# A change to a kernel

A Trainium2 kernel in Tile. Each change is traced through the code before it is run; then its result is given, and at the end why.

## The inputs

From the reference program:

~~~python
D_MODEL = 1024
BATCH = 1
SEQ = 512
DEPTH = 1
DEC_BATCH = 8
DEC_SEQ = 1
PAST_LEN = 1024
PAGE_SIZE = 128
D_MIX = D_MODEL
D_A = D_MIX // 2
D_B = D_MIX - D_A
H_A = 4
DV_A = D_A // H_A
DK_A = DV_A // 2
GATE_RANK = 16
GATE_TEMP = 16.0
GLA_CHUNK = 64
H_B = 8
HD_B = D_B // H_B
DILATED_GROUPS = ((128, 1), (512, 4), (2048, 16))
WINDOW = 2048
ATTN_BLOCK = 128
N_BUCKETS = 32
MAX_EXACT = 16
MAX_DISTANCE = 2048
LN_EPS = 1e-5
RMS_EPS = 1e-6
DEEPNORM_ALPHA = (2.0 * DEPTH) ** 0.25
DEEPNORM_BETA = (8.0 * DEPTH) ** -0.25
SPLITS = (H_A * DK_A, H_A * DK_A, D_A, GATE_RANK, D_A, D_B, D_B, D_B, D_B)
D_IN = 256 + 256 + 512 + 16 + 512 + 512 + 512 + 512 + 512
kernel_name = "hymba_gla_dilated_swa_deepnorm_step"
F32 = jnp.float32
_drawn_inputs = setup_inputs
def setup_inputs(seed: int = 0) -> dict:
    key = jax.random.key(seed)
    ks = jax.random.split(key, 14)
    w_past = min(WINDOW, PAST_LEN)
    x_prompt = jax.random.normal(ks[0], (BATCH, SEQ, D_MODEL), F32)
    x_sample = jax.random.normal(ks[1], (DEC_BATCH, DEC_SEQ, D_MODEL), F32)
    state_gla = 0.5 * jax.random.normal(ks[2], (DEPTH, DEC_BATCH, H_A, DK_A, DV_A), F32)
    cache_k_win = jax.random.normal(ks[3], (DEPTH, DEC_BATCH, w_past, H_B, HD_B), F32)
    cache_v_win = jax.random.normal(ks[4], (DEPTH, DEC_BATCH, w_past, H_B, HD_B), F32)
    col_scale = np.ones((D_IN,), np.float32)
    offs = np.cumsum((0,) + SPLITS)
    col_scale[offs[2]:offs[3]] = DEEPNORM_BETA
    col_scale[offs[7]:offs[8]] = DEEPNORM_BETA
    w_in = jax.random.normal(ks[5], (DEPTH, D_MODEL, D_IN), F32) * (D_MODEL ** -0.5) * jnp.asarray(col_scale)
    w_alpha2 = jax.random.normal(ks[6], (DEPTH, GATE_RANK, H_A * DK_A), F32) * (GATE_RANK ** -0.5)
    b_alpha = 0.1 * jax.random.normal(ks[7], (DEPTH, H_A * DK_A), F32)
    gla_norm_g = 1.0 + 0.02 * jax.random.normal(ks[8], (DEPTH, DV_A), F32)
    w_out = jax.random.normal(ks[9], (DEPTH, D_MIX, D_MODEL), F32) * (D_MIX ** -0.5) * DEEPNORM_BETA
    ln_g = 1.0 + 0.02 * jax.random.normal(ks[10], (DEPTH, D_MODEL), F32)
    ln_b = 0.02 * jax.random.normal(ks[11], (DEPTH, D_MODEL), F32)
    rel_bias = 0.5 * jax.random.normal(ks[12], (N_BUCKETS, H_B), F32)
    return {"x_prompt": x_prompt, "x_sample": x_sample, "state_gla": state_gla,
            "cache_k_win": cache_k_win, "cache_v_win": cache_v_win,
            "w_in": w_in, "w_alpha2": w_alpha2, "b_alpha": b_alpha, "gla_norm_g": gla_norm_g,
            "w_out": w_out, "ln_g": ln_g, "ln_b": ln_b, "rel_bias": rel_bias}
def setup_inputs(seed=0):
    import zlib
    import numpy as np
    out = dict(_drawn_inputs(seed))
    spreads = {}
    factors = {'cache_k_win': 3.086, 'gla_norm_g': 8.0, 'ln_g': 2.857, 'ln_b': 2.83, 'rel_bias': 5.071}
    for name, (base, spread) in spreads.items():
        noise = np.random.default_rng([zlib.crc32(name.encode()), seed]).standard_normal(out[name].shape)
        drawn = base * np.exp(spread * noise) if base else spread * noise
        out[name] = __import__('jax').numpy.asarray(drawn.astype(out[name].dtype))
    for name, factor in factors.items():
        out[name] = (out[name] * factor).astype(out[name].dtype)
    return out
~~~

## The kernel

This version passes the check below. Parts that the changes do not touch are left out, as marked.

~~~python
import math
from collections import defaultdict
from contextlib import ExitStack
import numpy as np
import concourse.bass as bass
import concourse.tile as tile
from concourse import mybir
from concourse._compat import with_exitstack
F32 = mybir.dt.float32
F32R = mybir.dt.float32r
I32 = mybir.dt.int32
BF16 = mybir.dt.bfloat16
# ... lines 13 to 16 left out
P = 128
DM = 1024
KT = DM // P
NP = 512
NB = 8
NT = NP + NB
TW = (NP // 2 + NB, NP // 2)
TS = (slice(0, TW[0]), slice(TW[0], NT))
TT = NP // P
Q0, QN = (0, P, TW[0], TW[0] + P), (P, P + NB, P, P)
HA, HB = 4, 8
GW = 256
ALPHA = 2.0 ** 0.25
LN_EPS = 1e-5
RMS_EPS = 1e-6
LEVELS = (32, 16, 8, 4, 2, 1)
CH = 64
NC = NP // CH
NEG = -1.0e30
OFF = dict(qa=0, ka=256, va=512, za=1024, ga=1040, qb=1552, kb=2064, vb=2576, gb=3088)
D_IN = 3600
C_ID = 0
C_ONE = 128
C_BLK = 129
C_E2 = 131
C_PN = 259
C_LN = 291
C_AV = 355
C_SG = 419
C_W = 547
C_M = len(LEVELS) * 32 + CH
T_P = 640
T_R = 23
# ... lines 50 to 55 stand in the diff
    sv=5,
    pt=4,
    t2=3, st=3,
    pr=6,
    t1=5, ob=4,
    m=6)
BANKS = dict(d=3, s=3, t=2)
FROM_POOL = 2500.0
TO_PE, FROM_PE, OTHER, AFTER_DMA, WITHIN = 600.0, 250.0, 150.0, 500.0, 120.0
LATE = 1600.0
SWITCH = 105
PIECE = 256
SPARE = 800.0
class Op:
    made = 0
    def __init__(self, eng, fn, args, kw):
        self.eng, self.fn, self.args, self.kw = eng, fn, args, kw
        Op.made += 1
        aps = [x for x in args if isinstance(x, bass.AP)]
        extra = [x for x in kw.values() if isinstance(x, bass.AP)]
        self.writes, self.reads = [aps[0]], aps[1:] + [x for k, x in kw.items() if isinstance(x, bass.AP) and k != "accum_out"]
        if "accum_out" in kw:
            self.writes.append(kw["accum_out"])
        if fn == "tensor_tensor_reduce":
            self.writes.append(self.reads.pop())
        n = max(size(x) for x in aps + extra)
        psum = any(x.tensor.space == bass.MemoryType.PSUM for x in aps)
        self.mode = None
        self.port = eng.name == "POOL" or (eng.name == "DVE" and len(aps) + len(extra) > 1 and not psum and n > 64)
        if fn == "dma_start":
            c = 640 if eng.name == "SP" else 100
# ... lines 87 to 129 left out
class Need:
    def __init__(self, tag, name, shape, dt=F32, spare=0):
        self.tags, self.name, self.shape, self.dt, self.spare = (tag,) if isinstance(tag, str) else tag, name, shape, dt, spare
# ... lines 133 to 300 left out
def trunk(ctx: ExitStack, tc: tile.TileContext, xT, xp, xs, state, ck, cv, w_in, wab, gnorm,
          w_out, ln_g, ln_b, rel_bias, c_f, c_m, c_t,
# ... lines 303 to 307 left out
    T, V, S, G, D = (plan.engines[n] for n in ("PE", "DVE", "ACT", "POOL", "SP"))
# ... lines 309 to 319 left out
    def cst(name, shape, dt=F32):
        return const.tile(shape, dt, name=name)
    def rsqrt(o, x, scale, eps, between=None):
        t = yield Need("m", "newton", [P, size(x)])
        t = t[:x.ap[0][1]]
        yield V.tensor_scalar(x, x, scale, eps, op0=ALU.mult, op1=ALU.add)
        yield S.activation(o, x, AF.Ln)
        yield S.activation(o, o, AF.Exp, scale=-0.5)
        if between:
            add(between, 5)
            yield S.activation(t, o, AF.Square)
            yield S.mul(t, t, x)
            yield S.activation(t, t, AF.Copy, scale=-0.5, bias=1.5)
            yield S.mul(o, o, t)
        else:
            yield V.tensor_tensor(t, o, o, op=ALU.mult)
            yield V.tensor_tensor(t, t, x, op=ALU.mult)
            yield V.tensor_scalar(x, o, -0.5, None, op0=ALU.mult)
            yield V.scalar_tensor_tensor(o, t, -3.0, x, op0=ALU.add, op1=ALU.mult)
        free(t)
    def copy(o, x):
        return V.tensor_copy(o, x), S.copy(o, x)
    def split(raw, hi, lo):
        yield S.copy(hi, raw)
        yield V.tensor_tensor(lo, raw, hi.bitcast(F32), op=ALU.subtract)
    cf = cst("cf", [P, C_E2])
    ident = cf[:, C_ID:C_ID + P]
    one = cf[:, C_ONE:C_ONE + 1]
    blk = cf[:, C_BLK:C_BLK + 2]
    cm_w = cst("cm", [P, C_M // 4], I32)
    cm = cm_w.bitcast(U8)[:, :len(LEVELS) * 32].rearrange("p (l t) -> p l t", t=32)
# ... lines 351 to 357 stand in the diff
    el = cst("el", [P, 2, NC])
    ssq, rmss = cst("ssq", [P, TT * HA]), cst("rmss", [P, TT * HA])
# ... lines 360 to 366 stand in the diff
    tabr = dram.tile([HB, T_R, T_P], F32, name="tabr")
    vad = dram.tile([NB, 512], F32, name="vad")
    qsd = dram.tile([NB, 512], F32, name="qsd")
    psd_s = dram.tile([64, 256], F32, name="psd_s")
    B = {}
    def make(key, need, n=1):
        B[key] = yield need
        if n > 1:
            plan.share(B[key], n)
        mark(key)
    class Group:
        def __init__(self, src, c0, name, width):
            self.src, self.c0, self.name, self.w = src, c0, name, width
            self.parts = width // P
            self.kk = KT // self.parts
            self.n = KT if width == P else 512 // width
            self.hi, self.lo, self.tiles = [], [], []
        def at(self, k):
            return At(self.name, k // self.n + 1)
        def load(self, i):
            raw = yield Need("r", f"raw{i}_{self.name}", [P, self.kk, self.w])
            k = (i * self.kk + KT // 2 * (self.src is w_out)) % KT
            rows = self.src[k * P:(k + self.kk) * P, self.c0:self.c0 + self.w]
            yield D.dma_start(raw, rows.rearrange("(k p) n -> p k n", p=P))
            raws.append((self, i, raw))
            mark("raw")
        def part(self, name):
            tags = ("w",)
            if self.src is w_out:
                tags += ("sv",) * (plan.marks["sample"] == 2) + ("pt",) * (plan.marks["ob1"] == 4) + ("g",)
            return (yield Need(tags, name + self.name, [P, self.kk, self.w], F32R, spare=tags[-1] == "g"))
# ... lines 398 to 428 left out
    zw = plan.alloc(Need("t1", "zw", [P, KT, 32]))
    wz = plan.alloc(Need("t1", "wz", [P, 256]))
    one16 = cst("one16", [P, 1])
# ... lines 432 to 441 left out
    def first_loads():
        za = w_in[:, OFF["za"]:OFF["za"] + 16].rearrange("(k p) n -> p k n", p=P)
        for n, a, *b in FIRST:
            if n == "x":
# ... lines 446 to 448 left out
                yield D.dma_start(xraw[a // 2][:, a % 2, c], xT[a * P:(a + 1) * P, c])
            else:
                if a % 4 == 0:
                    ka_raw.append((yield Need("r", f"raw_ka{a}", [P, 4, GW])))
                rows = w_in[a * P:b[0] * P, OFF["ka"]:OFF["ka"] + GW]
                yield D.dma_start(ka_raw[a // 4][:, a % 4:a % 4 + b[0] - a, :], rows.rearrange("(k p) n -> p k n", p=P))
            mark("first")
        yield D.dma_start(zw[:, :, :16], za)
        mark("zw")
        yield D.dma_start(cf, c_f[:, :C_E2])
        add(weight_loads(), 3)
        B["rb_raw"] = yield Need("t1", "rb_raw", [64, NB, HB])
        for i in range(2):
            yield D.dma_start(B["rb_raw"][i * 32:i * 32 + 32], rel_bias[:, None, :].to_broadcast([32, NB, HB]))
        yield D.dma_start(cm_w, c_m)
        mark("const")
        yield D.dma_start(gn, gnorm)
    ka_hl = []
    def first_splits():
        for j, (n, a, *b) in enumerate(FIRST):
            yield At("first", j + 1)
            if n == "x":
                c = b[0] if b else slice(0, NT)
                if a % 2 == 0 and c.start == 0:
                    for l in (xh, xl):
                        y = yield Need("g", f"xx{a}", [P, 2, NT], F32R)
                        xt.append(y)
                        l += [y[:, 0, :], y[:, 1, :]]
                yield from split(xraw[a // 2][:, a % 2, c], xh[a][:, c], xl[a][:, c])
                mark("xs")
            else:
                if a % 4 == 0:
                    hl = []
                    for x in ("hi", "lo"):
                        hl.append((yield Need("w", f"{x}_ka{a}", [P, 4, GW], F32R)))
                    ka_hl.append(hl)
                    for i in range(2):
                        g = groups[f"ka{i}"]
                        for l, y in zip((g.hi, g.lo), hl):
                            l += [y[:, k, i * P:i * P + P] for k in range(4)]
                r = slice(a % 4, a % 4 + b[0] - a)
                yield from split(ka_raw[a // 4][:, r, :], *(y[:, r, :] for y in ka_hl[a // 4]))
                for _ in range(a, b[0]):
                    mark("kas")
                if b[0] % 4 == 0:
# ... lines 494 to 500 stand in the diff
        yield V.tensor_tensor(rb[32:64], raw[32:], rb[32:64].bitcast(F32), op=ALU.subtract)
        free(raw)
        mark("rb")
        for key, shape in (("ks0", [P, 2, NP]), ("ks1", [P, 2, NP]), ("near", [P, 2, 8, 64])):
            B[key] = yield Need("g", key, shape)
            yield G.memset(B[key], 0.0)
            mark("zero_" + key)
    def three(ps, k, pairs):
        for i, (l, r) in enumerate(pairs):
            yield T.matmul(ps, l, r, start=k == 0 and i == 0, stop=k == KT - 1 and i == 2)
    def halves(k, u, g):
        h, l = xh[k][:, TS[u]], xl[k][:, TS[u]]
        return (g.hi[k], h), (g.hi[k], l), (g.lo[k], h)
    def feature(g, evac):
        yield At(g.name)
        for u in range(2):
            ps = yield bank("d", f"ps_{g.name}{u}")
            for k in range(KT):
                yield from three(ps[:, :TW[u]], k, halves(k, u, g))
            add(evac(ps, u), 2)
        g.done(0)
    def token(g, evac_f, evac):
        for f in range(2):
            fs = slice(f * P, f * P + P)
            ps = yield bank("d", f"ps_{g.name}f{f}")
            for k in range(KT):
                yield g.at(k)
                h, l = xh[k][:, TS[0]], xl[k][:, TS[0]]
                yield from three(ps[:, :TW[0]], k, ((g.hi[k][:, fs], h), (g.hi[k][:, fs], l), (g.lo[k][:, fs], h)))
            add(evac_f(ps, f), 2)
        for t in (2, 3):
            ps = yield bank("d", f"ps_{g.name}{t}")
            ts = slice(NB + t * P, NB + t * P + P)
# ... lines 534 to 538 left out
    def turn(ps):
        f = yield Need("t1", "feat", [P, GW])
# ... lines 541 to 543 left out
        for t in range(2):
            yield T.transpose(o[:, t * P:t * P + P], f[:, t * P:t * P + P], ident)
        return o, f
    def sample_rows(x, rows):
        ps = yield bank("t", "ps_rows")
        yield T.transpose(ps[:32, :P], x.rearrange("p m b -> p (m b)"), ident)
        yield copy(rows, ps[:32, :P])
        free(ps)
    def by_tile(x, n=4):
        return bass.AP(tensor=x.tensor, offset=x.offset, ap=[[P, n], [n * P, NB], [1, P]])
# ... lines 554 to 566 left out
    def dense():
        for _ in range(N_WARM):
            yield T.matmul(warm_ps, warm[:, :P], warm, start=True, stop=True)
# ... lines 570 to 585 left out
        yield Batch(T.matmul(pz[j * 32:j * 32 + 32, :QN[j]], zw[:, k, :], xraw[k // 2][:, k % 2, Q0[j]:Q0[j] + QN[j]],
                             start=k == 0, stop=k == KT - 1, skip_group_check=True)
# ... lines 588 to 624 left out
    def gate_decay(pz):
        zT = yield Need("t1", "zT", [P, QN[1]])
        yield At("const")
        yield V.tensor_reduce(one16, ident.rearrange("p (j r) -> p j r", r=32)[:, :, 16], axis=AX.X, op=ALU.add)
# ... lines 629 to 631 left out
        la = yield Need("g", "la", [P, 2 * NP + 2 * NB])
# ... lines 633 to 636 left out
        yield Batch(T.matmul(zp[j][:, m * QN[1]:m * QN[1] + QN[j]], wz[j * 32:j * 32 + 32, m * P:m * P + P], zT[j * 32:j * 32 + 32, :QN[j]],
                             start=m == 0, stop=m == 1, skip_group_check=True) for m in range(2) for j in range(TT))
# ... lines 639 to 644 left out
        for j in (0, 1, 4, 2, 3):
            z, o, to = parts_[j]
# ... lines 647 to 649 left out
            yield V.scalar_tensor_tensor(to, z, 0.0, o, op0=ALU.min, op1=ALU.subtract)
# ... lines 651 to 655 left out
            for m in range(2):
                yield V.tensor_tensor_scan(bv[:, m, j * P:j * P + P], keep, lv[:, m, j * P:j * P + P], 0.0, ALU.mult, ALU.add)
        free(zp[1], la)
        mark("b")
    def bias_table():
        yield At("const")
        tab = dram.tile([HB, T_P], F32, name="tab")
        raw = yield Need("g", "ct_raw", [66, T_D])
        yield D.dma_start(raw, c_t[:, :T_D])
# ... lines 665 to 667 left out
        tsb = yield Need("g", "tsb", [HB, T_P])
        yield V.memset(tsb[:, T_D:], NEG)
        yield At("rb")
        pt = yield bank("t", "ps_tab")
        yield T.matmul(pt[:HB, :T_D], rb[:, 0, :], ct, start=True, stop=True)
        yield copy(tsb[:, :T_D], pt[:HB, :T_D])
        free(pt)
        yield D.dma_start(tab, tsb)
        free(ct, tsb)
        yield D.dma_start(tabr, tab[:, None, :].to_broadcast([HB, T_R, T_P]))
        mark("tab")
    def gla_levels():
# ... lines 680 to 685 left out
        for li, h in enumerate(LEVELS):
# ... lines 687 to 689 left out
            yield V.tensor_tensor(d.rearrange("p (w x) -> p w x", x=2 * h), bv,
                                  bv[:, :, h - 1:h].to_broadcast([P, 2 * W, 2 * h]), op=ALU.subtract)
# ... lines 692 to 701 left out
            yield V.tensor_tensor(qs.rearrange("p m (w h) -> p m w h", h=h), qv[:, :, :, 1, :], dv[:, :, :, 1, :], op=ALU.mult)
            if h > 1:
                yield V.tensor_tensor(ks.rearrange("p m (w u h) -> p m w u h", u=2, h=h)[:, :, :, 0, :],
                                      kv[:, :, :, 0, :], dv[:, :, :, 0, :], op=ALU.mult)
# ... lines 706 to 716 left out
        for h2 in range(2):
            yield V.copy_predicated(B["near"][:, h2], cm_d[:, None, :].to_broadcast([P, 8, CH]),
                                    dg.rearrange("p (c u) -> p c u", u=2)[:, :, h2:h2 + 1].to_broadcast([P, 8, CH]))
        mark("att")
    def gla_level(made):
        w = 32
        ps = yield Pair(*(bank("s", f"ps_l{made[0][1]}{h2}") for h2 in range(2)))
        yield Batch(T.matmul(ps[h2][j * 64:j * 64 + 64, (i * 8 + c * 2 + m) * w:(i * 8 + c * 2 + m) * w + w],
# ... lines 725 to 729 left out
        for h2 in range(2):
            for i, (li, h, _, _) in enumerate(made):
                x = ps[h2][:, i * 8 * w:(i + 1) * 8 * w].rearrange("p (c w) -> p c w", w=w)
                o = B["near"][:, h2].rearrange("p c (w u h) -> p c w u h", u=2, h=h)[:, :, :, 1, :]
                mk = cm[:, li, :].rearrange("p (w h) -> p w h", h=h)[:, None].to_broadcast([P, 8, 32 // h, h])
# ... lines 735 to 737 left out
    def gla_diagonal():
# ... lines 739 to 741 left out
        qk = yield Need("g", "qk", [P, 2, NP])
        yield V.tensor_tensor(qk, B["qa"], B["ka"], op=ALU.mult)
        free(B["ka"])
        for cc in range(2):
            ps = yield bank("t", "ps_dg")
            for i in range(4):
                c, m = cc * 2 + i // 2, i % 2
                yield T.transpose(ps[:, i * P:i * P + P], qk[:, m, c * P:c * P + P], ident)
            yield V.tensor_reduce(dg[:, cc * 8:cc * 8 + 8], ps.rearrange("p (i d) -> p i d", d=64), axis=AX.X, op=ALU.add)
            free(ps)
        free(qk)
        mark("dg")
    def gla_state():
# ... lines 755 to 761 left out
        yield V.tensor_tensor(kdw, bw[:, :, CH - 1:CH].to_broadcast([P, 2 * NC, CH]), bw, op=ALU.subtract)
        yield S.activation(kd, kd, AF.Exp, scale=1.0 / 16)
        yield V.tensor_tensor(kd, kd, ka, op=ALU.mult)
# ... lines 765 to 767 left out
        for m in range(2):
            ps = yield bank("t", "ps_kt")
            for c in range(TT):
                yield T.transpose(ps[:, c * P:c * P + P], kd[:, m, c * P:c * P + P], ident)
# ... lines 772 to 779 left out
        for cc in range(2):
            kv = yield Pair(*(bank("s", f"ps_kv{cc}{j}") for j in range(2)))
            yield Batch(T.matmul(kv[j][u * 64:u * 64 + 64, (i * 2 + m) * P:(i * 2 + m) * P + P],
# ... lines 783 to 785 left out
            for i in range(2):
                for j in range(2):
# ... lines 788 to 791 left out
                    else:
                        for m in range(2):
                            yield V.scalar_tensor_tensor(st[n][:, m, :], st[n - 1][:, m, :], el[:, m, n:n + 1],
                                                         x[:, m * P:m * P + P], op0=ALU.mult, op1=ALU.add)
# ... lines 796 to 798 left out
        yield D.dma_start(st_p.rearrange("(m p) v -> p m v", p=P), st[NC - 1])
        free(B["st0"], B["st1"])
    def gla_queries():
# ... lines 802 to 805 left out
        for m in range(2):
            yield S.activation(e[:, m, CH:], B["b"].rearrange("p (m t) -> p m t", m=2)[:, m, CH:], AF.Exp, scale=1.0 / 16)
            yield V.tensor_tensor(qa[:, m, CH:], e[:, m, CH:], qa[:, m, CH:], op=ALU.mult)
        free(B["b"], e)
        mark("qd")
# ... lines 811 to 815 left out
    def gla_out(u):
        yield At("st", 4 * u + 3)
        va, near, qd = B[f"va{u}"], B["near"], B["qa"]
        st = [B[f"st{n // TT}"][:, n % TT] for n in range(4 * u + 3)]
        ps = yield Pair(*(bank("s", f"ps_oa{u}{h2}") for h2 in range(2)))
# ... lines 821 to 825 left out
        mm = Batch(T.matmul(half(h2, i, m, j), near[j * CH:j * CH + CH, h2, (2 * u + i) * 2 + m, :],
                            va[j * CH:j * CH + CH, i, (m * 2 + h2) * P:(m * 2 + h2) * P + P],
                            start=i + m == 0, stop=False, skip_group_check=True) for i, m, h2, j in every)
        for i, m, h2, j in every:
            n = 4 * u + 2 * i + j
            for t in (0, 32) if n else ():
                mm.append(T.matmul(half(h2, i, m, j)[t:t + 32], qd[h2 * 64:h2 * 64 + 64, m, n * CH + t:n * CH + t + 32],
                                   st[n - 1][h2 * 64:h2 * 64 + 64, m, :], start=False, stop=i + m == 2, skip_group_check=True))
        yield mm
        free(qd, near, va, B["st0"])
# ... lines 836 to 841 left out
    def gla_head(u, j, ps, po):
        c = 2 * u + j
        oc = B[f"oa{u}"][:, j, :]
        sq = yield Need("t2", "sq", [P, 512])
# ... lines 846 to 850 left out
        for h2, m, i, sl in heads:
            r = rmss[:, i:i + 1]
            yield V.tensor_scalar(oc[:, sl], po[h2, j, m], r, None, op0=ALU.mult), S.mul(oc[:, sl], po[h2, j, m], r)
        free(*ps)
        mark(f"oa_done{c}")
    def parts(n, own, m, scale):
        def evac(ps, u):
            if n == "q":
                h, l = (B[f"q{x}{u}"][:, m, :] for x in "hl")
            else:
                h, l = (B[f"kp{m}"][:, x, u * 256:u * 256 + 256] for x in range(2))
            yield S.mul(h, ps[:, :256], scale)
            yield V.scalar_tensor_tensor(l, ps[:, :256], scale, h.bitcast(F32), op0=ALU.mult, op1=ALU.subtract)
            if u == 0:
                yield S.mul(own[:, m, :], ps[:, 256:TW[0]], scale)
            mark(f"{n}b{m}{u}")
            mark(f"{n}b")
            if n == "k":
                add(keys_out(ps, m, u), 2)
            else:
                free(ps)
        return evac
    def keys_out(ps, m, u):
        if m % 2 + u == 0:
            yield from make(f"kw{m // 2}", Need("g", f"kw{m // 2}", [P, 2, NP]))
        yield At(f"kw{m // 2}")
        yield V.transpose(B[f"kw{m // 2}"][:, m % 2, u * 256:u * 256 + 256], ps[:, :256])
        free(ps)
        mark("kw")
    def keys_store():
        yield At("kw", 8)
        yield At("y0_done", 1)
        for i in range(2):
            kw = B[f"kw{i}"].rearrange("p m (b j) -> p m b j", j=32)
            for m in range(2):
                for a in range(4):
                    c = (2 * i + m) * P + a * 32
                    yield D.dma_start(kw_p[:, c:c + 32].rearrange("(b i) j -> i b j", i=32), kw[a * 32:a * 32 + 32, m])
# ... lines 889 to 897 stand in the diff
        else:
            free(rows)
        mark(n + "_out")
    def va_into(i):
        def evac_f(ps, f):
            c = slice(i * GW + f * P, i * GW + f * P + P)
            yield copy(vat[:, 2 * i + f, :], ps[:, GW:TW[0]])
            mark("vat")
            ps, f_t = yield from turn(ps)
            free(f_t)
            yield copy(B["va0"][:, :, c], ps[:, :GW].rearrange("p (t c) -> p t c", t=2))
            mark("va_done")
            free(ps)
        def evac(ps, t):
            yield copy(B["va1"][:, t - 2, i * GW:i * GW + GW], ps)
            free(ps)
            mark("va_done")
        return evac_f, evac
    def vb_into(i):
        def evac_f(ps, f):
            c = slice(i * GW + f * P, i * GW + f * P + P)
            yield copy(vnt[:, 2 * i + f, :], ps[:, GW:TW[0]])
            mark("vnt")
            ps, raw = yield from turn(ps)
            free(raw)
            yield copy(B["v0"][:, :, c], ps[:, :GW].rearrange("p (t c) -> p t c", t=2))
            free(ps)
            mark(f"vb{i}0")
        def evac(ps, t):
            yield copy(B["v1"][:, t - 2, i * GW:i * GW + GW], ps)
            free(ps)
            mark(f"vb{i}1")
        return evac_f, evac
    def values_store(u):
        for i in range(2):
            yield At(f"vb{i}{u}", 2)
        yield D.dma_start(vw_p[u * GW:u * GW + GW, :].rearrange("(t p) c -> p t c", p=P), B[f"v{u}"])
    def strips():
        yield At("tab")
        yield At("qb", 1)
        for pi in range(2):
            w = 256 * (pi + 1)
            for h in range(HB):
# ... lines 941 to 945 left out
                yield D.dma_start(strip, bass.AP(tensor=row.tensor, offset=row.offset + P - 1 + 512 - w,
                                                 ap=[[T_P - 16, 8], [T_P - 1, 16], [1, w]]))
                mark(f"strip{h}{pi}")
    def scores(m, pi, qt):
# ... lines 950 to 963 left out
        ps = yield Pair(*(bank(("s", "d"), f"ps_s{2 * m + v}{q}") for v, q in every))
        pr, ps = ({(v, q): z[every.index((v, q if own else qt[0]))] for v in range(2) for q in qt} for z in (pr, ps))
        kp, qx = B[f"kp{m}"], [B[f"q{x}{pi}"] for x in "hl"]
        yield Batch(T.matmul(ps[v, q][:, cols[q]], qx[a][v * 64:v * 64 + 64, m, (q % 2) * P:(q % 2) * P + P],
                             kp[v * 64:v * 64 + 64, b, :(q + 1) * P], start=i == 0, stop=i == 2, skip_group_check=True)
# ... lines 969 to 976 left out
    def softmax(h, q, ps_all, pr_all, cols):
        ps, pr = ps_all[:, cols], pr_all[:, cols]
# ... lines 979 to 983 left out
        mx, sums = ms[:, 0:1], ms[:, 1:2]
        yield V.tensor_tensor_reduce(pr, ps, strip[:, w - n:], -1.0, 3.0e38, ALU.add, ALU.min, mx)
        free(ps_all, strip)
        yield S.activation(pr, pr, AF.Exp, bias=mx, scale=-1.0, accum_out=sums)
        yield V.reciprocal(sums, sums)
        yield V.tensor_scalar(pr, pr, sums, None, op0=ALU.mult), S.mul(pr, pr, sums)
# ... lines 990 to 995 left out
        for k in range(q + 1):
            yield T.transpose(pt[:, k * P:k * P + P], pr[:, k * P:k * P + P], ident)
# ... lines 998 to 1001 left out
        if h == HB - 1 and j == 1:
            mark("scores")
    def weighted(g, pi):
# ... lines 1005 to 1012 left out
        pts = [B[f"pt{h}{pi}"] for h in hs]
        every = [(k, h) for k in range(last + 1) for h in range(4)]
        yield Batch(T.matmul(pv[h % 2 * 64:h % 2 * 64 + 64, h // 2 * GW + (P if k == last else 0):h // 2 * GW + GW],
                             B[f"v{k // 2}"][:, k % 2, (4 * g + h) * 64:(4 * g + h) * 64 + 64], pts[h][:, k, P if k == last else 0:],
                             start=k == 0 and h < 2, stop=k == last, skip_group_check=True) for k, h in every)
        free(*pts)
        yield copy(B[f"obT{pi}{g}"].rearrange("p m t -> p (m t)"), pv)
        free(pv)
        for m in (2 * g, 2 * g + 1):
            mark(f"ob{pi}{m}")
            mark(f"ob{pi}")
        if plan.marks[f"ob{pi}"] == 4 and pi:
            free(B["v0"], B["v1"])
    def sample_queries():
        yield At("qb", 8)
        yield from sample_rows(q_s, q_rows)
        yield D.dma_start(by_tile(qsd), q_rows)
        for bi in range(NB):
            qbc = yield Need("t2", f"qbc{bi}", [P, 512])
            yield D.dma_start(qbc, qsd[bi:bi + 1, :].to_broadcast([P, 512]))
            past = yield Need("sv", f"past{bi}", [P, 2, 512])
            yield D.dma_start(past, ck[bi])
            add(sample_logit(bi, past, qbc), 50)
    def sample_logit(bi, past, qbc):
        for k in range(2):
            for c in range(0, 512, PIECE):
                x = past[:, k, c:c + PIECE]
                yield G.tensor_tensor(x, x, qbc[:, c:c + PIECE], op=ALU.mult)
        yield V.tensor_reduce(lt[:, :, bi * 8:bi * 8 + 8], past.rearrange("p k (h d) -> p k h d", d=64), axis=AX.X, op=ALU.add)
        free(past, qbc)
        mark("lt")
# ... lines 1044 to 1052 stand in the diff
        prod = yield Need("t1", "prod", [32, P])
# ... lines 1054 to 1063 stand in the diff
        cts = yield Need("t2", "cts", [66, T_W - T_D], F32R)
        yield V.tensor_copy(cts, raw)
        free(raw)
# ... lines 1067 to 1078 stand in the diff
        free(ps)
        yield V.reciprocal(sum_s, sum_s)
# ... lines 1081 to 1087 stand in the diff
        free(sel)
        yield At("vnt_out")
        yield V.tensor_tensor(o_bs, vnt, pn[:, :32].rearrange("p (m b) -> p m b", b=NB), op=ALU.mult)
        free(pn)
        yield At("o_pv", NB)
        yield V.tensor_tensor(o_bs, o_bs, o_pv, op=ALU.add)
        mark("o_bs")
        mark("sample")
    def sample_values():
        yield At("psd_s")
        for bi in range(NB):
            vv = yield Need("sv", f"vv{bi}", [P, 2, 512])
            yield D.dma_start(vv, cv[bi])
            pb = yield Need("sv", f"pb{bi}", [P, 4, 256])
            row = psd_s[bi * 8:bi * 8 + 8, :]
            for h2 in range(2):
                yield D.dma_start(pb[h2 * 64:h2 * 64 + 64],
                                  bass.AP(tensor=row.tensor, offset=row.offset + h2 * 256, ap=[[0, 64], [512, 4], [1, 256]]))
            add(sample_value(bi, vv, pb), 26)
        mark("sv_free")
    def sample_value(bi, vv, pb):
        vf = vv.rearrange("p k f -> p (k f)")
        pf = pb.rearrange("p m k -> p (m k)")
        for c in range(0, 2 * 512, PIECE):
            x = vf[:, c:c + PIECE]
            yield G.tensor_tensor(x, x, pf[:, c:c + PIECE], op=ALU.mult)
        yield V.tensor_reduce(o_pv[:, :, bi], vf.rearrange("p (m k) -> p m k", m=4), axis=AX.X, op=ALU.add)
        free(vv, pb)
        mark("o_pv")
    a_s, o_e, qk_s = cst("a_s", [P, 2, NB]), cst("o_e", [P, P]), cst("qk_s", [32, 1])
    def sample_past():
        yield At("la_s")
# ... lines 1120 to 1133 stand in the diff
        yield V.memset(qx, 0.0)
        qx_d = bass.AP(tensor=qx.tensor, offset=qx.offset, ap=[qx.ap[0], [130, NB // 2], [64, 2], [32, 2], [1, 2]])
        for m in range(2):
            yield V.tensor_tensor(qx_d[:, :, :, m], qd[:, m, :].rearrange("p (c d) -> p c d", d=2)[:, :, :, None].to_broadcast([P, NB // 2, 2, 2]),
                                  blk[:, None, None, :].to_broadcast([P, NB // 2, 2, 2]), op=ALU.mult)
        free(tmp)
        s4s = []
        for i in range(2):
            s4s.append((yield Need("sv", f"s4{i}", [P, 4, 2, P])))
            yield D.dma_start(s4s[i].rearrange("p b m v -> p (b m) v"),
                              state[i * 4 * 256:(i + 1) * 4 * 256, :].rearrange("(b p) v -> p b v", p=P))
        og = yield bank(("s", "t"), "ps_og")
        yield Batch(T.matmul(og[j % 4 * 32:j % 4 * 32 + 32, :P], qx[:, j * 32:j * 32 + 32], s4s[j // 8][:, j // 2 % 4, j % 2, :],
                             start=j < 4, stop=j >= 12, skip_group_check=True) for j in range(16))
        free(qx, *s4s)
        yield copy(o_e, og[:, :P])
        free(og)
        mark("o_e")
    def sample_state():
        yield At("vat_out")
        for i in range(2):
            s4 = yield Need("sv", f"s5{i}", [P, 4, 2, P])
            yield D.dma_start(s4.rearrange("p b m v -> p (b m) v"),
                              state[i * 4 * 256:(i + 1) * 4 * 256, :].rearrange("(b p) v -> p b v", p=P))
            v4 = yield Need("sv", f"v4{i}", [P, 4, 2, P])
            for h2 in range(2):
                yield D.dma_start(v4[h2 * 64:h2 * 64 + 64],
                                  bass.AP(tensor=vad.tensor, offset=vad.offset + 4 * i * 512 + h2 * P,
                                          ap=[[0, 64], [512, 4], [256, 2], [1, P]]))
            for bb in range(4):
                bi = i * 4 + bb
                for m in range(2):
                    yield S.mul(s4[:, bb, m, :], s4[:, bb, m, :], a_s[:, m, bi:bi + 1])
                    yield V.scalar_tensor_tensor(s4[:, bb, m, :], v4[:, bb, m, :], ka_s[:, m, bi:bi + 1], s4[:, bb, m, :],
                                                 op0=ALU.mult, op1=ALU.add)
            yield D.dma_start(st_s[i * 4 * 256:(i + 1) * 4 * 256, :].rearrange("(b p) v -> p b v", p=P),
                              s4.rearrange("p b m v -> p (b m) v"))
            free(v4, s4)
        mark("sample")
# ... lines 1173 to 1181 stand in the diff
        free(to, B["vat_rows"])
        o_r = yield Need("t1", "o_r", [P, P])
        yield V.tensor_tensor(o_r, og[:, :P], o_e, op=ALU.add)
        free(og)
        sq = yield Need("t1", "sq_r", [P, P])
        ss, rs = cst("ss_s", [P, 1]), cst("rs_s", [P, 1])
        yield S.activation(sq, o_r, AF.Square, accum_out=ss)
        free(sq)
        yield from rsqrt(rs, ss, 1.0 / P, RMS_EPS)
        yield V.tensor_scalar(o_r, o_r, rs, None, op0=ALU.mult)
        ps = yield bank("t", "ps_ort")
        yield T.transpose(ps[:, :P], o_r, ident)
        free(o_r)
        for d in range(2):
            yield copy(o_as.rearrange("p (c d m u) -> p c d m u", d=2, m=2, u=2)[:, :, d],
                       ps[:, d * 64:d * 64 + 64].rearrange("p (m c u) -> p c m u", m=2, u=2)[:, :4])
        free(ps)
        mark("o_as")
    def gate_into(n, own, m):
        def evac(ps, u):
            n_u = TW[u]
            sg = yield Need("t1", "sg", [P, TW[0]])
            sg = sg[:, :n_u]
            yield S.activation(sg, ps[:, :n_u], AF.Exp, scale=-1.0)
            yield S.activation(sg, sg, AF.Ln, bias=1.0)
            yield S.activation(sg, sg, AF.Exp, scale=-1.0)
            yield V.tensor_tensor(B[f"{n}{u}"][:, m, :], ps[:, :256], sg[:, :256], op=ALU.mult)
            mark(f"{n}{u}{m}")
            mark(f"{n}{u}_done")
            if u == 0:
                yield V.tensor_tensor(own[:, m, :], ps[:, 256:n_u], sg[:, 256:], op=ALU.mult)
# ... lines 1213 to 1224 left out
    def mix_a(u, j):
# ... lines 1226 to 1230 left out
        ps = yield bank("t", "ps_oat")
        for hd in range(HA):
            yield T.transpose(ps[:, hd * P:hd * P + P], oa[:, j, hd * P:hd * P + P], ident)
        gv, pv = (x.rearrange("p (m v) t -> p m v t", v=2) for x in (ga[:, :, tl], ps.rearrange("p (h t) -> p h t", t=P)))
        for h2, to, of in ((0, slice(0, P), slice(0, P)), (1, slice(0, CH), slice(CH, P)), (1, slice(CH, P), slice(0, CH))):
            yield V.scalar_tensor_tensor(gv[:, :, h2, to], pv[:, :, h2, of], gn, gv[:, :, h2, to], op0=ALU.mult, op1=ALU.mult)
# ... lines 1237 to 1242 left out
    def mix_b(u, m):
# ... lines 1244 to 1247 left out
        yield V.tensor_tensor(gb, gb, B[f"obT{u}{m // 2}"][:, m % 2], op=ALU.mult)
# ... lines 1249 to 1254 left out
    def mix_sample_a():
# ... lines 1256 to 1259 left out
        yield V.scalar_tensor_tensor(gas, o_as.rearrange("p (b h) -> p b h", h=HA), gn, gas, op0=ALU.mult, op1=ALU.mult)
        yield from split(ga_s, B["mha0"][:, :, GW:], B["mla0"][:, :, GW:])
        mark("mix_sa")
    def mix_sample_b():
# ... lines 1264 to 1266 left out
        yield V.tensor_tensor(gb_s, gb_s, o_bs, op=ALU.mult)
        yield from split(gb_s, B["mhb0"][:, :, GW:], B["mlb0"][:, :, GW:])
        mark("mix_sb")
    def ln_rows():
        yield At("y0_done", 1)
        for n, src in (("gamma", ln_g), ("beta", ln_b)):
            B[n] = yield Need("g", n, [P, DM])
            yield D.dma_start(B[n], src.to_broadcast([P, DM]))
            mark("ln")
    def residual(t):
# ... lines 1277 to 1282 left out
        B["stats", t] = cst(f"stats{t}", [P, 4, 6])
        yield D.dma_start(y, xp[t * P:t * P + P, :])
# ... lines 1285 to 1288 left out
        ps = yield bank("d", f"ps_y{t}{c // GW}")
# ... lines 1290 to 1297 left out
        ps = []
# ... lines 1299 to 1311 left out
            hi, lo = w.hi[k][:, c:c + P], w.lo[k][:, c:c + P]
            yield from three(ps[:, :TW[0]], k, ((hi, mh), (lo, mh), (hi, ml)))
    def out_turn(g, f, ps):
        feat = yield Need("t1", "feat_y", [P, GW])
        yield copy(feat, ps[:, :GW])
        yield copy(yts[:, 2 * g + f, :], ps[:, GW:TW[0]])
        mark("yts")
        free(ps)
        if f == 0:
            yield from make(f"yt{g}", bank("t", f"ps_yt{g}"))
        else:
            yield At(f"yt{g}")
        for t in range(2):
            yield T.transpose(B[f"yt{g}"][:, t * GW + f * P:t * GW + f * P + P], feat[:, t * P:t * P + P], ident)
        free(feat)
        mark(f"yt_in{g}")
        if plan.marks[f"yt_in{g}"] == 2:
            plan.share(B[f"yt{g}"], 2)
            for t in range(2):
                add(out_evac(t, g, B[f"yt{g}"][:, t * GW:t * GW + GW]), 2)
    def out_evac(t, g, ps):
        yield At(f"y{t}")
        y, st = B["y", t], B["stats", t]
        c = slice(g * GW, g * GW + size(ps))
        yield V.scalar_tensor_tensor(y[:, c], y[:, c], ALPHA, ps, op0=ALU.mult, op1=ALU.add)
        free(ps)
        for i in range(g, g + size(ps) // GW):
            yield V.bn_stats(st[:, i, :], y[:, i * GW:i * GW + GW])
            mark(f"y{t}_done")
        if plan.marks[f"y{t}_done"] == 4:
            add(norm(t), 7 if t == 3 else 9)
# ... lines 1343 to 1363 stand in the diff
        sq = yield Need("t1", "sq_s", [64, P])
# ... lines 1365 to 1371 stand in the diff
        yield V.scalar_tensor_tensor(y, y, rstd, gamma, op0=ALU.mult, op1=ALU.mult)
        yield V.tensor_tensor(y, y, beta, op=ALU.add)
        yield D.dma_start(by_tile(y_s, KT), y)
        free(w)
    def norm(t):
        y, st = B["y", t], B["stats", t]
        mv, rstd = cst(f"mv{t}", [P, 2]), cst(f"rstd{t}", [P, 1])
        yield V.bn_aggr(mv, st.rearrange("p a b -> p (a b)"))
        ws = (512, 512) if t == 3 else (DM,)
        cs = [slice(sum(ws[:i]), sum(ws[:i]) + w) for i, w in enumerate(ws)]
        def centre():
            yield At("ln", 2)
            for c in cs:
                yield V.scalar_tensor_tensor(y[:, c], y[:, c], mv[:, 0:1], B["gamma"][:, c], op0=ALU.subtract, op1=ALU.mult)
                mark(f"centred{t}")
        yield from rsqrt(rstd, mv[:, 1:2], 1.0, LN_EPS, centre())
        mark(f"rstd{t}")
        for i, c in enumerate(cs):
            yield At(f"centred{t}", i + 1)
            yield V.scalar_tensor_tensor(y[:, c], y[:, c], rstd, B["beta"][:, c], op0=ALU.mult, op1=ALU.add)
            yield D.dma_start(y_p[t * P:t * P + P, c], y[:, c])
        free(y)
    nc.scalar.preload_act_table_set("natural_log_exp_and_others")
    warm = plan.alloc(Need("t1", "warm", [P, 512], BF16))
    nc.vector.memset(warm, 0.0)
    warm_ps = plan.alloc(bank("t", "warm_ps"))
    add(clear(), 0)
    add(first_loads(), 0)
    add(first_splits(), 1)
    add(fills(), 9)
    add(dense(), 100)
# ... lines 1403 to 1412 left out
    add(sample_v(vat, "vat", by_tile(vad)), 12)
# ... lines 1414 to 1422 left out
    for pi in range(2):
        for n in "ab":
            add(mix_tiles(n, pi), 13)
        for h in range(HB):
# ... lines 1427 to 1445 left out
def constants():
# ... lines 1447 to 1452 left out
    f[:64, C_E2:C_E2 + P] = (r[:, None] % 2) == (p[None] // 64)
    col = np.arange(32)
    f[:64, C_PN:C_PN + 32] = (r[:, None] // 8 == col[None] % 8) & ((r[:, None] % 8) // 2 == col[None] // 8)
    f[:32, C_LN:C_LN + 64] = (col[:, None] % 8 == r[None] // 8) & (col[:, None] // 8 == (r[None] % 8) // 2)
    f[:64, C_AV:C_AV + 64] = (r[:, None] % 8 == r[None] % 8) / DM
    hd, bi = col // 8, col % 8
    f[col, C_SG + bi % 2 * 64 + hd // 2 * 32 + bi // 2 * 2 + hd % 2] = 1.0
# ... lines 1460 to 1478 left out
def kernel(x_prompt, x_sample, state_gla, cache_k_win, cache_v_win, w_in, w_alpha2, b_alpha, gla_norm_g,
# ... lines 1480 to 1495 left out
    ins = {
        "xT": np.concatenate([xp[:256], xs, xp[256:]], axis=0).T, "xp": xp, "xs": xs,
# ... lines 1498 to 1501 left out
        "c_f": f, "c_m": m, "c_t": t,
# ... lines 1503 to 1515 left out
~~~

## The check

Each version is built for the chip and then run in the instruction-level simulator with its race detector on. The run must end, and the outputs must be finite and agree with the reference within bounds. A version can fail by a data race, a semaphore race, a deadlock, NaN or inf, wrong values, a read of memory that it has not written, or a refusal by the build. The simulator fills memory that was never written with NaN and refuses most reads of bytes that still belong to an earlier tile. Tile gives a tile its slot at its first write; tiles of one tag take their slots in the order in which the code first writes them, while other ready work may be reordered; a deadlock over slots is found when the kernel is built.

## Change 1, to the kernel above

~~~diff
--- before.py
+++ after.py
@@ -50,6 +50,7 @@
 T_D = 512
 T_W = T_D + 258
 N_WARM = 8
+ROWS = 66
 SLOTS = dict(
     g=23,
     w=6, r=3,
@@ -351,7 +352,8 @@
     cm_d = cm_w.bitcast(U8)[:, len(LEVELS) * 32:]
     gn = cst("gn", [P, 1])
     keep = cst("keep", [P, P])
-    rb = cst("rb", [66, NB, HB], F32R)
+    rb_w = cst("rb", [ROWS, ROWS], F32R)
+    rb = rb_w[:, :64].rearrange("p (b h) -> p b h", b=NB)
     ka_s, qa_s = cst("ka_s", [P, 2, NB]), cst("qa_s", [P, 2, NB])
     la_s = cst("la_s", [P, 2, NB])
     dg = cst("dg", [P, TT * HA])
@@ -360,7 +362,9 @@
     q_s, k_s = cst("q_s", [P, 4, NB]), cst("k_s", [P, 4, NB])
     q_rows = cst("q_rows", [32, P])
     vnt, vat = cst("vnt", [P, 4, NB]), cst("vat", [P, 4, NB])
-    lt = cst("lt", [P, 2, 64])
+    lt_w = cst("lt", [P, 130])
+    lt = lt_w[:, :P].rearrange("p (k r) -> p k r", k=2)
+    sums_s, pn_r = cst("sums_s", [ROWS, 2]), cst("pn_r", [ROWS, 32])
     o_pv, o_bs, o_as = cst("o_pv", [P, 4, NB]), vnt, cst("o_as", [P, NB * HA])
     yts = lt[:, 0, :].rearrange("p (m b) -> p m b", b=NB)
     ga_s, gb_s = cst("ga_s", [P, 4, NB]), cst("gb_s", [P, 4, NB])
@@ -494,7 +498,11 @@
                     free(ka_raw[a // 4])
         add(weight_splits(), 19.3)
     def fills():
-        yield V.memset(rb.bitcast(F32)[64:66], 1.0)
+        yield V.memset(rb_w.bitcast(F32)[:, 64:], 0.0)
+        yield V.memset(rb_w.bitcast(F32)[64:, :64], 1.0)
+        yield V.memset(lt_w[:, P:], 0.0)
+        for x in (sums_s, pn_r):
+            yield V.memset(x[64:], 0.0)
         yield At("const")
         raw = B["rb_raw"]
         yield S.copy(rb[:64], raw)
@@ -889,9 +897,11 @@
             free(B[f"kw{i}"])
     def sample_v(x, n, out):
         yield At(n, 4)
-        rows = yield Need("t1", n + "_rows", [32, P])
-        yield from sample_rows(x, rows)
-        yield D.dma_start(out, rows)
+        rows = yield Need("t1", n + "_rows", [ROWS, P])
+        if n == "vat":
+            yield V.memset(rows, 0.0)
+        yield from sample_rows(x, rows[:32])
+        yield D.dma_start(out, rows[:32])
         if n == "vat":
             B["vat_rows"] = rows
             mark("vat_rows")
@@ -1044,9 +1054,9 @@
     def sample_softmax():
         yield At("kb", 8)
         yield At("lt", 5)
-        sel = yield Need("t1", "sel", [64, C_AV - C_E2])
-        yield D.dma_start(sel, c_f[:64, C_E2:C_AV])
-        e2, pnm, m32 = sel[:, :P], sel[:, C_PN - C_E2:C_PN - C_E2 + 32], sel[:32, C_LN - C_E2:]
+        sel = yield Need("t1", "sel", [ROWS, C_AV - C_E2])
+        yield D.dma_start(sel, c_f[:ROWS, C_E2:C_AV])
+        e2, pnm, m32 = sel[:, :P], sel[:64, C_PN - C_E2:C_PN - C_E2 + 32], sel[:32, C_LN - C_E2:]
         k_rows = yield Need("t1", "k_rows", [32, P])
         yield from sample_rows(k_s, k_rows)
         yield D.dma_start(by_tile(kw_s), k_rows)
@@ -1054,10 +1064,11 @@
         yield V.tensor_tensor(prod, q_rows, k_rows, op=ALU.mult)
         free(k_rows)
         ln_new = cst("ln_new", [32, 2])
-        l32 = yield Need("t1", "l32", [32, NB * HB])
+        l32 = yield Need("t1", "l32", [ROWS, ROWS])
+        yield V.memset(l32, 0.0)
         yield V.tensor_reduce(ln_new, prod.rearrange("p (h d) -> p h d", d=64), axis=AX.X, op=ALU.add)
         free(prod)
-        yield V.tensor_tensor(l32.rearrange("p (r u) -> p r u", u=2), ln_new[:, None, :].to_broadcast([32, 32, 2]),
+        yield V.tensor_tensor(l32[:32, :64].rearrange("p (r u) -> p r u", u=2), ln_new[:, None, :].to_broadcast([32, 32, 2]),
                               m32.rearrange("p (r u) -> p r u", u=2), op=ALU.mult)
         raw = yield Need("pr", "cts_raw", [66, T_W - T_D])
         yield D.dma_start(raw, c_t[:, T_D:])
@@ -1067,12 +1078,12 @@
         yield At("lt", NB)
         ps = yield bank("t", "ps_sl")
         sl_ = ps[:64, :257]
-        yield T.matmul(ps[:64, :258], rb.rearrange("p b h -> p (b h)"), cts, start=True, stop=False, skip_group_check=True)
-        yield T.matmul(ps[:64, 256:257], l32, one[:32], start=False, stop=False, skip_group_check=True)
+        yield T.matmul(ps[:ROWS, :258], rb_w, cts, start=True, stop=False, skip_group_check=True)
+        yield T.matmul(ps[:ROWS, 256:257], l32, one[:ROWS], start=False, stop=False, skip_group_check=True)
         for k in range(2):
-            yield T.matmul(ps[:64, k * P:k * P + P], lt[:, k, :], ident, start=False, stop=k == 1, skip_group_check=True)
+            yield T.matmul(ps[:ROWS, k * P:k * P + P], lt_w[:, k * 64:k * 64 + ROWS], ident, start=False, stop=k == 1, skip_group_check=True)
         free(cts, l32)
-        mx_s, sum_s, pn_r = cst("mx_s", [64, 1]), cst("sum_s", [64, 1]), cst("pn_r", [64, 32])
+        mx_s, sum_s = cst("mx_s", [64, 1]), cst("sum_s", [64, 1])
         yield V.tensor_reduce(mx_s, sl_, axis=AX.X, op=ALU.max, negate=True)
         p_s = yield Need("t2", "p_s", [64, 257])
         yield S.activation(p_s, sl_, AF.Exp, bias=mx_s, accum_out=sum_s)
@@ -1081,7 +1092,7 @@
         yield V.tensor_scalar(p_s, p_s, sum_s, None, op0=ALU.mult)
         yield D.dma_start(psd_s, p_s[:, :256])
         mark("psd_s")
-        yield V.tensor_scalar(pn_r, pnm, p_s[:, 256:257], None, op0=ALU.mult)
+        yield V.tensor_scalar(pn_r[:64], pnm, p_s[:, 256:257], None, op0=ALU.mult)
         free(p_s)
         pn = yield bank("t", "ps_pn")
         yield T.matmul(pn[:, :32], e2, pn_r, start=True, stop=True)
@@ -1120,14 +1131,15 @@
         yield At("ka_done", 4)
         yield At("qa_done", 4)
         yield S.activation(a_s, la_s, AF.Exp, scale=1.0 / 16)
-        tmp = yield Need("t1", "tmp_s", [P, 4, 2, NB])
-        qd, qk, qkh = tmp[:, 0], tmp[:, 1], tmp[:, 2:]
+        tmp = yield Need("t1", "tmp_s", [P, 7, 2, NB])
+        yield V.memset(tmp[:, 2:], 0.0)
+        qd, qk, qkh = tmp[:, 0], tmp[:, 1], tmp[:, 2:4]
         yield V.tensor_tensor(qd, qa_s, a_s, op=ALU.mult)
         yield V.tensor_tensor(qk, qa_s, ka_s, op=ALU.mult)
         for u in range(2):
             yield V.tensor_scalar(qkh[:, :, u, :], qk, blk[:, u:u + 1], None, op0=ALU.mult)
         ps = yield bank("t", "ps_qk")
-        yield T.matmul(ps[:32, 0:1], qkh.rearrange("p m u b -> p (m u b)"), one, start=True, stop=True)
+        yield T.matmul(ps[:80, 0:1], tmp[:, 2:].rearrange("p m u b -> p (m u b)"), one, start=True, stop=True)
         yield V.tensor_copy(qk_s, ps[:32, 0:1])
         free(ps)
         qx = yield Need("t2", "qx", [P, 16 * 32])
@@ -1173,9 +1185,9 @@
     def sample_gla():
         yield At("o_e")
         yield At("vat", 1)
-        to = yield Need("t1", "to_rows", [32, P])
-        yield D.dma_start(to, c_f[:32, C_SG:])
-        yield V.tensor_scalar(to, to, qk_s, None, op0=ALU.mult)
+        to = yield Need("t1", "to_rows", [ROWS, P])
+        yield D.dma_start(to, c_f[:ROWS, C_SG:C_SG + P])
+        yield V.tensor_scalar(to[:32], to[:32], qk_s, None, op0=ALU.mult)
         yield At("vat_rows")
         og = yield bank(("s", "t"), "ps_ov")
         yield T.matmul(og[:, :P], to, B["vat_rows"], start=True, stop=True)
@@ -1343,21 +1355,21 @@
     def residual_sample():
         yield At("wo0_", 1)
         w = yield Need("t2", "w_s", [64, 3, P])
-        avg = yield Need("t2", "avg", [64, 64])
+        avg = yield Need("t2", "avg", [ROWS, ROWS])
         yield D.dma_start(w[:, 0], by_tile(xs, KT))
         for i, src in enumerate((ln_g, ln_b)):
             yield D.dma_start(w[:, 1 + i], bass.AP(tensor=src.tensor, offset=src.offset, ap=[[P, KT], [0, NB], [1, P]]))
-        yield D.dma_start(avg, c_f[:64, C_AV:C_SG])
+        yield D.dma_start(avg, c_f[:ROWS, C_AV:C_AV + ROWS])
         y, gamma, beta = w[:, 0], w[:, 1], w[:, 2]
         yield At("yts", KT)
         ps = yield bank("t", "ps_ys")
         yield T.transpose(ps[:64, :P], yts.rearrange("p m b -> p (m b)"), ident)
         yield V.scalar_tensor_tensor(y, y, ALPHA, ps[:64, :P], op0=ALU.mult, op1=ALU.add)
         free(ps)
-        sums, rstd = cst("sums_s", [64, 2]), cst("rstd_s", [64, 1])
+        sums, rstd = sums_s[:64], cst("rstd_s", [64, 1])
         yield V.tensor_reduce(sums[:, 0:1], y, axis=AX.X, op=ALU.add)
         ps = yield bank("t", "ps_ms")
-        yield T.matmul(ps[:64, 0:1], avg, sums[:, 0:1], start=True, stop=True)
+        yield T.matmul(ps[:ROWS, 0:1], avg, sums_s[:, 0:1], start=True, stop=True)
         yield V.tensor_copy(sums[:, 0:1], ps[:64, 0:1])
         free(ps)
         yield V.tensor_scalar(y, y, sums[:, 0:1], None, op0=ALU.subtract)
@@ -1365,7 +1377,7 @@
         yield S.activation(sq, y, AF.Square, accum_out=sums[:, 1:2])
         free(sq)
         ps = yield bank("t", "ps_vs")
-        yield T.matmul(ps[:64, 0:1], avg, sums[:, 1:2], start=True, stop=True)
+        yield T.matmul(ps[:ROWS, 0:1], avg, sums_s[:, 1:2], start=True, stop=True)
         yield V.tensor_copy(sums[:, 1:2], ps[:64, 0:1])
         free(ps, avg)
         yield from rsqrt(rstd, sums[:, 1:2], 1.0, LN_EPS)
~~~

### Trace

1. The hunks, in order.
- `ROWS = 66`: a new constant.
- `rb_w` [66,66] F32R replaces `rb`; `rb` is a view of columns 0..63.
- `lt_w` [128,130] replaces `lt`; `sums_s` [66,2] and `pn_r` [66,32] move to the top.
- `fills`: memsets on `rb_w`, `lt_w[:, P:]`, `sums_s[64:]`, `pn_r[64:]`.
- `sample_v`: `rows` ("t1") grows to 66 partitions, zeroed for "vat".
- `sample_softmax`: `sel` loads 66 rows; `l32` becomes [66,66], zeroed; `ps_sl` matmuls write 66 partitions; `pn_r[:64]` is written.
- `sample_past`: `tmp` becomes [128,7,2,8]; the `ps_qk` matmul writes 80 partitions.
- `sample_gla`: `to` loads 66 rows; the `ps_ov` matmul contracts over 66.
- `residual_sample`: `avg` [66,66]; `ps_ms`, `ps_vs` matmuls contract over 66 and write 66 partitions.

2. Is every byte of `rb_w` written before `T.matmul(ps[:ROWS, :258], rb_w, cts, ...)`? The first memset covers partitions 0..65, columns 64..65. The second covers partitions 64..65, columns 0..63. `S.copy(rb[:64], raw)` covers partitions 0..63, columns 0..63, and `rb[32:64]` is then replaced by the low part. All 66×66 elements are covered. Columns 64..65 are zero, so output partitions 64..65 hold 0. `rb[:, 0, :]` in `bias_table` is still columns 0..7, with 1.0 on rows 64..65. The row is 66×4 = 264 bytes; every start is 4-byte aligned. Start partitions are 0, 32 and 64. Whether a float32r stationary of 66 columns is legal, the Trainium skill does not state outright; its page "PSUM — Partial Sum Buffer" reports M=70 and float32r matmuls running, each clearing whole quadrants. The write order comes from Tile's dependency tracking, and `At("rb")` guards the bias table.

3. The `ps_sl` group, by written-bits. The first matmul has `start=True` and 66 output partitions: three quadrants, partitions 0..95, cleared over the bank, then set on columns 0..257. The second writes column 256 with `start=False` and accumulates. K is 66: `l32` is memset whole, then `l32[:32, :64]` is written, and `one[:ROWS]` comes from the loaded `cf`. Rows 32..65 of `l32` are zero, so the sum equals the old 32-row sum provided `one` is finite. For k=0 the stationary is `lt_w[:, 0:66]` into columns 0..127; for k=1 it is `lt_w[:, 64:130]` into columns 128..255. 64+66 = 130 is the tile's width. Output partitions 64..65 receive stray finite values for k=0 and zeros for k=1; the reader is `sl_ = ps[:64, :257]`, which excludes them.

4. Are `lt_w` columns 64..65 written for k=0? `lt[:, k, r]` is column k·64+r. `sample_logit` writes `lt[:, :, bi*8:bi*8+8]`: bi=0 gives columns 0..7 and 64..71, bi=4 gives 32..39 and 96..103, bi=7 gives 56..63 and 120..127. `At("lt", NB)` precedes the matmuls, so 0..127 are written; 128..129 come from `V.memset(lt_w[:, P:], 0.0)`. `fills` is added at the start (`add(fills(), 9)`) and these memsets precede its first `At`, whereas the softmax waits for `At("kb", 8)`. How the planner ranks them is in lines left out.

5. The alias `yts = lt[:, 0, :]` is columns 0..63 with row pitch 130. `out_turn` writes it; the k=0 matmul reads it as before, and the extra columns 64..65 and 128..129 are not touched by `yts`. No new overlap arises. The transpose input `yts.rearrange("p m b -> p (m b)")` remains 64 contiguous elements.

6. `ps_pn`: `T.matmul(pn[:, :32], e2, pn_r, ...)` now has K=66 on both sides. `e2` rows 64..65 come from `c_f[:ROWS, C_E2:C_AV]`, an input; `f[:64, C_E2:C_E2 + P]` fills only 64 rows, and the creation of `f` is left out. `pn_r[64:]` is zero from `fills`, so any finite constant contributes nothing. `pn_r[:64]`, `pnm` and `p_s[:, 256:257]` each span partitions 0..63. The line `D.dma_start(cf, c_f[:, :C_E2])` into a [128,131] tile shows `c_f` has 128 rows, so row 65 is in bounds.

7. `rows`. `sample_v` sets `B["vat_rows"]` only for "vat", where `V.memset(rows, 0.0)` covers all 66 partitions before `copy(rows[:32], ...)`. For the other name partitions 32..65 stay unwritten; the only reader is `D.dma_start(out, rows[:32])`. Bytes per partition stay 512. The memset comes after `At(n, 4)` and straight after the `Need`, so the slot is first written slightly earlier within the same generator and held until the same `free`.

8. `ps_ov`. `to` loads `c_f[:66, 419:547]`; 547 = `C_W`, in bounds. Only `to[:32]` is scaled by `qk_s` [32,1]. Rows 32..65 multiply the zero rows of `vat_rows`. `f[col, C_SG + ...]` sets rows 0..31 only. The product is unchanged, and `sample_gla` waits on `At("vat_rows")`.

9. `tmp`. Size 7·2·8·4 = 448 bytes, below `sg` in the same tag (264·4 = 1056). `V.memset(tmp[:, 2:], 0.0)` covers elements 32..111, then `qkh` = `tmp[:, 2:4]` overwrites 32..63 on the same engine, a dependency Tile tracks. The stationary is 5·16 = 80 columns, matching `ps[:80, 0:1]`. Columns 0..31 keep the (m,u,b) order; `V.tensor_copy(qk_s, ps[:32, 0:1])` reads only those. `qd` at `tmp[:, 0]` lies outside the memset.

10. `avg`. It loads `c_f[:66, 355:421]`, two columns into `C_SG`. Those columns feed output partitions 64..65 only: bi=0, hd=0 sets column 419 and hd=1 sets 420, finite ones. Rows 64..65 multiply `sums_s[64:]`, zeroed in both columns. Column 0 rows 0..63 come from the `tensor_reduce`, column 1 from `accum_out=sums[:, 1:2]`, each ahead of its matmul. Both copies read `ps[:64, 0:1]`. `rsqrt` slices `t[:x.ap[0][1]]` = 64 partitions, as `sums` is `sums_s[:64]`.

11. Slots and space. No `Need` is added or removed and each `free` names the same tiles. `l32` is 264 bytes, `sel` 224·4 = 896, `avg` 264; all lie under their tags' larger tiles. Constants grow by 8 bytes for `rb_w` and 8 for `lt_w`, some tens of bytes with padding; the total cannot be formed, since the first `SLOTS` sizes depend on left-out code. The `l32` memset follows `free(k_rows)`, with `sel`, `prod`, `l32` live, three of five "t1" slots; `prod` is freed only after its reduce, which needs nothing from `l32`. `l32` now takes its slot one instruction before `prod` is released, but the planner already granted it at that point. `tmp` is likewise first written directly after its `Need`.

12. Weighing. Every widened operand is fully written, every added contraction row meets a zero, and every added output partition is unread. No wait is removed. The riskiest new access is the k=1 read `lt_w[:, 64:130]`, closed by `V.memset(lt_w[:, P:], 0.0)`; next comes the 66-row read of `vat_rows`, closed by its memset. Residual risks are a build refusal over the 66-column float32r stationary or space, and a changed planner order; none follows from the printed lines. The forecast is a pass.

Verdict before the run: it passes the check (chance of passing: 77 in 100).

### Result

The version passed the check.

## Why change 1 passed

A near version read memory that it had not written, or went out of bounds:

~~~text
RuntimeError: Attempt to read data for psum tensor ps_sl_2065 (id: 97) accessed memory that's potentially conflicting with
  - ps_pt12_2013 (line 182, id: 91)
~~~

From that version to this one:

~~~diff
--- before.py
+++ after.py
@@ -353,5 +353,6 @@
     gn = cst("gn", [P, 1])
     keep = cst("keep", [P, P])
-    rb = cst("rb", [66, NB, HB], F32R)
+    rb_w = cst("rb", [ROWS, ROWS], F32R)
+    rb = rb_w[:, :64].rearrange("p (b h) -> p b h", b=NB)
     ka_s, qa_s = cst("ka_s", [P, 2, NB]), cst("qa_s", [P, 2, NB])
     la_s = cst("la_s", [P, 2, NB])
@@ -498,5 +499,6 @@
         add(weight_splits(), 19.3)
     def fills():
-        yield V.memset(rb.bitcast(F32)[64:66], 1.0)
+        yield V.memset(rb_w.bitcast(F32)[:, 64:], 0.0)
+        yield V.memset(rb_w.bitcast(F32)[64:, :64], 1.0)
         yield V.memset(lt_w[:, P:], 0.0)
         for x in (sums_s, pn_r):
@@ -1077,5 +1079,5 @@
         ps = yield bank("t", "ps_sl")
         sl_ = ps[:64, :257]
-        yield T.matmul(ps[:64, :258], rb.rearrange("p b h -> p (b h)"), cts, start=True, stop=False, skip_group_check=True)
+        yield T.matmul(ps[:ROWS, :258], rb_w, cts, start=True, stop=False, skip_group_check=True)
         yield T.matmul(ps[:ROWS, 256:257], l32, one[:ROWS], start=False, stop=False, skip_group_check=True)
         for k in range(2):
~~~

The weak place is the `ps_sl` group, where `start=False` matmuls now write 66 partitions. The opening line keeps it right: `T.matmul(ps[:ROWS, :258], rb_w, cts, start=True, ...)` writes partitions 0..65, columns 0..257, before anything adds there.

In the near version the opener wrote `ps[:64, :258]`, two quadrants, while `T.matmul(ps[:ROWS, 256:257], l32, one[:ROWS], start=False, ...)` reached partitions 64..65 in the third. The Trainium skill, "PSUM — Partial Sum Buffer", gives the rule: a first matmul clears written-bits only on the quadrants it writes, and a later one adds where a bit is still set. The bits there were likely left set by the bank's earlier user, so the accumulate read bytes of `ps_pt12_2013` under the name `ps_sl_2065`, the pair the message names. The message names no instruction; this matmul is the likely one, as the first to reach those partitions. In the original kernel all four matmuls stayed in `ps[:64]`.

A 66-partition output needs a 66-column stationary, hence `rb_w` [66, 66], whose columns 64..65 `V.memset(rb_w.bitcast(F32)[:, 64:], 0.0)` fills. On a chip the near version's stale sums would land in partitions that `sl_ = ps[:64, :257]` excludes; not run.

The trace in hindsight. Step 3 decided it: the `start=True` matmul with 66 output partitions covers three quadrants before the accumulating ones, and step 2 showed `rb_w` fully written. The trace did not rank this opener as the riskiest access in step 12, though the near version fails exactly there.

Step 4 rested on left-out planner lines for the order of `fills`, step 6 on the left-out creation of `f`, and step 11 on a space total it could not form. The result settles these for this build and simulator run, along with step 2's doubt that the build accepts a 66-column float32r stationary; the chip is not run.

To carry over. When a change widens the output partitions of matmuls in one PSUM accumulation group, check that the `start=True` matmul reaches every quadrant that the `start=False` ones reach and, on the columns that it writes itself, every partition that they reach there, unread padding included, and that its widened stationary is fully written.
